# A change to a kernel

A Trainium2 kernel in raw Bass. Each change is traced through the code before it is run; then its result is given, and at the end why.

## The inputs

From the reference program:

~~~python
D_MODEL = 2048
BATCH = 1
SEQ = 256
DEPTH = 1
DEC_BATCH = 8
DEC_SEQ = 1
PAST_LEN = 2048
PAGE_SIZE = 128
HEAD_DIM = 64
N_HEADS_A = 16
N_KV_A = 2
G_A = N_HEADS_A // N_KV_A
N_HEADS_B = 16
D_A = N_HEADS_A * HEAD_DIM
D_B = N_HEADS_B * HEAD_DIM
D_MIX = D_A + D_B
D_IN = D_A + 2 * N_KV_A * HEAD_DIM + 3 * D_B
WINDOW_A = 128
DILATIONS = ((128, 1), (512, 4), (2048, 16))
WINDOW_B_MAX = 2048
ROT_DIM = HEAD_DIM // 4
ROPE_THETA = 500000.0
D_FF = 5632
CONV_W = 3
BLOCK = 128
EPS = 1e-6
NEG = -1e30
kernel_name = 'hymba_swa_sink_dilated_convffn_step'
_drawn_inputs = setup_inputs
def setup_inputs(seed: int = 0) -> dict:
    key = jax.random.key(seed)
    ks = jax.random.split(key, 24)
    def nrm(k, shape, scale):
        return jax.random.normal(k, shape, jnp.float32) * scale
    na = min(WINDOW_A, PAST_LEN)
    nbf = min(WINDOW_B_MAX, PAST_LEN)
    return {
        'x_prompt': nrm(ks[0], (BATCH, SEQ, D_MODEL), 1.0),
        'x_sample': nrm(ks[1], (DEC_BATCH, DEC_SEQ, D_MODEL), 1.0),
        'cache_a_k': nrm(ks[2], (DEPTH, DEC_BATCH, na, N_KV_A, HEAD_DIM), 1.0),
        'cache_a_v': nrm(ks[3], (DEPTH, DEC_BATCH, na, N_KV_A, HEAD_DIM), 1.0),
        'cache_b_k': nrm(ks[4], (DEPTH, DEC_BATCH, nbf, N_HEADS_B, HEAD_DIM), 1.0),
        'cache_b_v': nrm(ks[5], (DEPTH, DEC_BATCH, nbf, N_HEADS_B, HEAD_DIM), 1.0),
        'state_conv': nrm(ks[6], (DEPTH, DEC_BATCH, CONV_W - 1, D_FF), 1.0),
        'w_in': nrm(ks[7], (DEPTH, D_MODEL, D_IN), D_MODEL ** -0.5),
        'w_out': nrm(ks[8], (DEPTH, D_MIX, D_MODEL), D_MIX ** -0.5),
        'attn_sinks': nrm(ks[9], (DEPTH, N_KV_A, G_A), 0.5),
        'g_out_a': 1.0 + nrm(ks[10], (DEPTH, D_A), 0.05),
        'g_out_b': 1.0 + nrm(ks[11], (DEPTH, D_B), 0.05),
        'g_pre_mix': 1.0 + nrm(ks[12], (DEPTH, D_MODEL), 0.05),
        'g_post_mix': 1.0 + nrm(ks[13], (DEPTH, D_MODEL), 0.05),
        'g_pre_ffn': 1.0 + nrm(ks[14], (DEPTH, D_MODEL), 0.05),
        'g_post_ffn': 1.0 + nrm(ks[15], (DEPTH, D_MODEL), 0.05),
        'w_gate': nrm(ks[16], (DEPTH, D_MODEL, D_FF), D_MODEL ** -0.5),
        'w_up': nrm(ks[17], (DEPTH, D_MODEL, D_FF), D_MODEL ** -0.5),
        'conv_w': nrm(ks[18], (DEPTH, CONV_W, D_FF), CONV_W ** -0.5),
        'conv_b': nrm(ks[19], (DEPTH, D_FF), 0.02),
        'w_down': nrm(ks[20], (DEPTH, D_FF, D_MODEL), D_FF ** -0.5),
    }
def setup_inputs(seed=0):
    import zlib
    import numpy as np
    out = dict(_drawn_inputs(seed))
    spreads = {}
    factors = {'attn_sinks': 4.401, 'conv_b': 4.979}
    for name, (base, spread) in spreads.items():
        noise = np.random.default_rng([zlib.crc32(name.encode()), seed]).standard_normal(out[name].shape)
        drawn = base * np.exp(spread * noise) if base else spread * noise
        out[name] = __import__('jax').numpy.asarray(drawn.astype(out[name].dtype))
    for name, factor in factors.items():
        out[name] = (out[name] * factor).astype(out[name].dtype)
    return out
~~~

## The kernel

This version passes the check below. Parts that the changes do not touch are left out, as marked.

~~~python
from contextlib import ExitStack
import numpy as np
import concourse.bass as bass
from concourse import mybir
F32 = mybir.dt.float32
F32R = mybir.dt.float32r
ALU = mybir.AluOpType
ACT = mybir.ActivationFunctionType
AX = mybir.AxisListType
P = 128
D_MODEL, D_FF = 2048, 5632
HD, H_A, KV_A, H_B = 64, 16, 2, 16
SEQ, NDEC, PAST = 256, 8, 2048
TOK = SEQ + NDEC
ROT, THETA, EPS = 16, 500000.0, 1e-6
SCALE = HD ** -0.5
WINDOW_A = 128
DILATIONS = ((128, 1), (512, 4), (2048, 16))
NEG = 1e30
MT = D_MODEL // P
OT = 8
FT = D_FF // P
CH = 1024
RING = 4
G_IN = 17
G_OUT = D_MODEL // 256
G_FF = D_FF // 256
N_IN, N_OUTA, N_OUTB, N_GU, N_DOWN = G_IN * 4, G_OUT * 2, G_OUT * 2, G_FF * 8, 2 * FT
CHUNKS = N_IN + N_OUTA + N_OUTB + N_GU + N_DOWN
SUMS = MT // 2
OUT_V = 5
STEPS = N_IN + N_OUTA
N_ATT = STEPS
B_OUTB = STEPS
B_GU = B_OUTB + N_OUTB
B_DOWN = B_GU + N_GU
KEYS_B = 320
KB = KEYS_B + 1
KA = WINDOW_A + 1
KSPLIT_B = ((0, 128), (128, 256), (256, KB))
KSPLIT_A = ((0, 65), (65, KA))
C_GPM, C_GQM, C_GPF, C_GQF = 0, 16, 32, 48
C_GOUT = 64
C_CW = 80
C_CB = C_CW + 3 * FT
C_ST = C_CB + FT
C_SINK = C_ST + FT * 16
C_SROW = C_SINK + H_A
N_PAR = C_SROW + 1
T_MA, T_MB, T_COS, T_SIN, T_MD = 0, 384, 768, 768 + TOK, 768 + 2 * TOK
N_TAB = T_MD + KB
SWAP = list(range(8, 16)) + list(range(0, 8)) + list(range(16, 32))
def groups_in():
    order = [("kvA", 0, 4)] + [("qA", t, t) for t in range(4)]
    for t in range(4):
        order += [("qB", t, 5 + t), ("kB", t, 9 + t), ("vB", t, 13 + t)]
    return order
GROUPS = groups_in()
GI = {(kind, t): gi for gi, (kind, t, _) in enumerate(GROUPS)}
PAIRS = 16
def group_end(gi):
    return 4 * (gi + 1) if gi < G_IN else N_IN + 2 * (gi - G_IN + 1)
def make_plan():
    plan = {n: [] for n in range(-1, N_ATT + 1)}
    add = lambda n, *s: plan[n].append(s)
    for gi in range(G_IN):
        add(4 * gi + 4, "evac", gi)
    for g in range(G_OUT):
        add(N_IN + 2 * g + 2, "evac", G_IN + g)
    add(2, "ss")
    add(3, "ss2")
    add(5, "vtr", 4)
    add(6, "vdec")
    add(8, "aload")
    for p in range(PAIRS):
        n = 9 + 4 * p
        add(n, "S", p)
        add(n + 1, "R", p)
        add(n + 2, "T", p, 0)
        add(n + 3, "T", p, 1)
        add(n + 5, "O", p)
    add(22, "aS")
    add(24, "aR")
    add(26, "aV")
    add(27, "aO")
    for t in range(4):
        e = 12 * t + 32
        add(e + 1, "vtr", t)
        add(e + 2, "vdx", t)
        for v, steps in enumerate(((-3, -2, 0, 3, 4), (4, 5, 6, 7, 8))):
            for kind, at in zip(("qsel", "bS", "bR", "bV", "bO"), steps):
                add(e + at, kind, 2 * t + v)
    for X, q, n in ((0, 0, 28), (0, 1, 42), (1, 0, 64), (1, 1, 76)):
        add(n, "sq", X, q)
        add(n + 1, "N", X, q)
    add(53, "NF", 0)
    add(78, "NF", 1)
    for j in range(OT):
        add(54 + j, "G", 0, j, j + 1)
    for j in range(0, OT, 2):
        add(79 + j // 2, "G", 1, j, j + 2)
    return plan
PLAN = make_plan()
MISC = [s for n in sorted(PLAN) for s in PLAN[n]
        if s[0] in ("ss", "ss2", "vtr", "vdx", "vdec", "aS", "aR", "aV", "aO", "bS", "bR", "bV", "bO", "N", "NF")]
def misc(kind, *args):
    return MISC.index((kind,) + args)
class Line:
    def __init__(self, eng, sem):
        self.eng, self.sem, self.n, self.at = eng, sem, 0, 0
    def do(self, ins):
        ins.then_inc(self.sem, 1)
        self.n += 1
        return self.n
    def need(self, n):
        self.eng.wait_ge(self.sem, self.at + n)
    def step(self, ins):
        self.need(self.do(ins))
    def loop(self, i, per):
        self.at, self.start, self.per = i * per, self.n, per
    def end(self, trips):
        assert self.n - self.start == self.per
        self.at = 0
        self.n = self.start + trips * self.per
def build(nc, d):
    ctx = ExitStack()
    with ctx:
        def sem(name):
            return ctx.enter_context(nc.semaphore(name))
        def sb(name, shape, dt=F32, into=ctx):
            return into.enter_context(nc.sbuf_tensor(name, shape, dt))
        xT = sb("xT", [P, MT, TOK])
        raw = sb("raw", [P, RING, CH])
        wh = sb("wh", [P, RING, CH], F32R)
        wl = sb("wl", [P, RING, CH], F32R)
        par = sb("par", [P, N_PAR])
        ident = sb("ident", [P, P])
        ones = sb("ones", [P, P])
        eps = sb("eps", [P, 1])
        rB = sb("rB", [P, TOK])
        rms = sb("rms", [P, TOK])
        with ExitStack() as over:
            hh = sb("hh", [P, MT, TOK], F32R, over)
        ysq = sb("ysq", [P, MT, TOK])
        with ExitStack() as over:
            hl = sb("hl", [P, MT, TOK], F32R, over)
        yT = sb("yT", [P, MT, TOK])
        with ExitStack() as att:
            def sa(name, shape, dt=F32):
                return sb(name, shape, dt, att)
# ... lines 151 to 172 left out
            PT = sa("PT", [P, 2, 384])
# ... lines 174 to 178 left out
                xsq = sb("xsq", [P, MT, TOK], F32, a2)
# ... lines 180 to 187 left out
        NU = SEQ + 2 + 3 * NDEC
        with ExitStack() as ffn:
# ... lines 190 to 193 left out
            U = sb("U", [P, 2, NU], F32, ffn)
# ... lines 195 to 200 left out
        def per_head(c):
            return small[:, c:c + 8].rearrange("p (t a b) -> p t a b", t=2, a=2)
        mn, ll, es, rl = (per_head(c) for c in (0, 16, 32, 48))
        oT = (oT0, oT1)
        amn, al, aes, ari = (small[:, c:c + 1] for c in (74, 75, 76, 77))
        bmn, bl = (small[:, c:c + 1] for c in (78, 79))
        bri = [small[:, c:c + 1] for c in (80, 81)]
        sinkn = small[:, 82:82 + H_A + 1]
        ps = ctx.enter_context(nc.psum_tensor("ps", [P, 8, 512], F32))
        B_S, B_T, B_M = 4, 6, 7
        x_landed = [sem(f"x_landed{c}") for c in range(4)]
        gains_landed, par_landed = sem("gains_landed"), sem("par_landed")
        tab_landed = sem("tab_landed")
        raw_landed = [sem(f"raw_landed{c}") for c in range(RING)]
        hi_ready = sem("hi_ready")
        lo_ready = sem("lo_ready")
        weights_used = sem("weights_used")
        xh_ready = sem("xh_ready")
        xl_ready = sem("xl_ready")
        const_ready = sem("const_ready")
        xsq_ready = sem("xsq_ready")
# ... lines 222 to 234 left out
        q_zero = sem("q_zero")
# ... lines 236 to 261 left out
        dve_line, act_line, pool_line = sem("dve_line"), sem("act_line"), sem("pool_line")
        block = ctx.enter_context(nc.Block())
        def chunk(base, i, per, j):
            return i * per + (base + j), (base + j) % RING, i * (per // RING) + (base + j) // RING
        def vn_free(t):
            return 8 + 2 * (t - 2) + 2
        @block.sync
        def _(sp):
            def load(c, src):
                n, slot, _ = c
                if not isinstance(n, int) or n >= RING:
                    sp.wait_ge(lo_ready, n - (RING - 1))
                sp.dma_start(raw[:, slot], src).then_inc(raw_landed[slot], 16)
            sp.dma_start(par[:, 0:C_CW], d["par"][:, 0:C_CW]).then_inc(gains_landed, 16)
            sp.dma_start(xT[:, 0:4], d["x"][:, 0:4]).then_inc(x_landed[0], 16)
            load(chunk(0, 0, 4, 0), d["w_in"][GROUPS[0][2], 0])
            for c in range(1, 4):
                sp.dma_start(xT[:, 4 * c:4 * c + 4], d["x"][:, 4 * c:4 * c + 4]).then_inc(x_landed[c], 16)
                load(chunk(0, 0, 4, c), d["w_in"][GROUPS[0][2], c])
            sp.dma_start(par[:, C_CW:], d["par"][:, C_CW:]).then_inc(par_landed, 16)
            sp.dma_start(ident[:], d["ident"]).then_inc(tab_landed, 16)
            sp.dma_start(tab[:], d["tab"]).then_inc(tab_landed, 16)
            for n in range(4, N_IN):
                load(chunk(n, 0, 4, 0), d["w_in"][GROUPS[n // 4][2], n % 4])
            with sp.Fori(0, (N_OUTA + N_OUTB) // 4) as i:
                for j in range(4):
                    load(chunk(N_IN, i, 4, j), d["w_out"][i * 4 + j])
            for c in range(4):
                load(chunk(B_GU, 0, 8, 2 * c), d["w_gate"][c])
                load(chunk(B_GU, 0, 8, 2 * c + 1), d["w_up"][c])
# ... lines 292 to 299 left out
            for jj in (0, 1, 5, 2, 3, 6, 4, 7):
                sp.wait_ge(out_ready[jj], 1)
                sp.dma_start(d["out_y"][:, 2 * jj:2 * jj + 2], yT[:, 2 * jj:2 * jj + 2]).then_inc(stored, 16)
            sp.wait_ge(stored, 16 * (MT // 2))
        @block.scalar
        def _(act):
            line = Line(act, act_line)
            def split(c):
                n, slot, lap = c
                act.wait_ge(raw_landed[slot], lap * 16 + 16)
                if not isinstance(n, int) or n >= RING:
                    act.wait_ge(weights_used, n - (RING - 1))
                nc.scalar.copy(wh[:, slot], raw[:, slot]).then_inc(hi_ready, 1)
            def free_misc(ins):
                ins.then_inc(misc_free, 1)
            def stage(kind, *a):
# ... lines 316 to 318 left out
                elif kind == "ss2":
                    act.wait_ge(misc_ready, misc(kind, *a) + 1)
                    act.wait_ge(const_ready, 1)
                    free_misc(nc.scalar.activation(rms[:], ps[:, B_M, 0:TOK], ACT.Sqrt, bias=eps[:],
                                                   scale=1.0 / (32 * D_MODEL)))
                elif kind == "vtr":
                    T, = a
# ... lines 326 to 387 left out
                elif kind == "bV":
                    u, = a
                    act.wait_ge(misc_ready, misc(kind, *a) + 1)
                    act.wait_ge(b_rec, u + 1)
                    nc.scalar.activation(oR[:], ps[:, B_M, 0:256], ACT.Copy, scale=bri[u % 2]).then_inc(misc_free, 1)
                elif kind == "bO":
                    u, = a
# ... lines 395 to 402 left out
                elif kind == "sq":
                    X, q = a
                    act.wait_ge(o_taken, 8 * X + 4 * q + 4)
                    act.wait_ge(misc_free, (misc("bO", 4 * q + 3) if X else misc("aO")) + 1)
                    if (X, q) != (0, 0):
                        act.wait_ge(misc_ready, (misc("N", X, 0) if q else misc("N", 0, 1)) + 1)
                    nc.scalar.activation(sq4[:], oT[X][:, 4 * q:4 * q + 4], ACT.Square).then_inc(squares_ready, 1)
                elif kind == "N":
                    X, q = a
                    act.wait_ge(misc_ready, misc(kind, *a) + 1)
                    nc.scalar.copy(part[:, q], ps[:, B_M, 0:TOK]).then_inc(misc_free, 1)
                elif kind == "NF":
                    X, = a
                    act.wait_ge(misc_ready, misc(kind, *a) + 1)
                    nc.scalar.activation(rms[:], ps[:, B_M, 0:TOK], ACT.Sqrt, bias=eps[:],
                                         scale=1.0 / (32 * OT * P)).then_inc(misc_free, 1)
                elif kind == "G":
                    X, j0, j1 = a
                    for j in range(j0, j1):
                        act.wait_ge(o_normed, OT * X + j + 1)
                        dst = hh[:, j] if X else oBh[:, j]
                        nc.scalar.activation(dst, oT[X][:, j], ACT.Copy,
                                             scale=par[:, C_GOUT + 8 * X + j:C_GOUT + 8 * X + j + 1]).then_inc(oh_ready, 1)
            act.wait_ge(const_ready, 1)
            line.do(nc.scalar.activation(small[:, 100:101], eps[:], ACT.Copy))
            act.wait_ge(gains_landed, 16)
            for j in range(MT):
                if j % 4 == 0:
                    act.wait_ge(x_landed[j // 4], 16)
                nc.scalar.activation(hh[:, j], xT[:, j], ACT.Copy,
                                     scale=par[:, C_GPM + j:C_GPM + j + 1]).then_inc(xh_ready, 1)
                if j in (3, 7, 11):
                    split(chunk(0, 0, 4, j // 4))
            for n in range(N_ATT):
                split(chunk(0, 0, 4, n + 3))
                for s in PLAN[n]:
                    stage(*s)
            for s in PLAN[N_ATT]:
                stage(*s)
            act.wait_ge(const_ready, 1)
            line.step(nc.scalar.activation(small[:, 100:101], eps[:], ACT.Sqrt))
            with act.Fori(0, G_OUT // 2) as i:
                line.loop(i, 2)
                for g in range(2):
# ... lines 447 to 449 left out
                    act.wait_ge(ysq_used, i * 2 + (g + 1))
                    nc.scalar.activation(sq[:], yT[:, bass.ds(i * 4 + 2 * g, 2)], ACT.Square).then_inc(ysq_ready, 1)
                    act.wait_ge(ysq_ready, i * 2 + (g + 1))
                    for k in range(2):
# ... lines 454 to 460 left out
            act.wait_ge(sum_ready, 1)
            nc.scalar.activation(rms[:], ps[:, B_M, 0:TOK], ACT.Sqrt, bias=eps[:], scale=1.0 / D_MODEL).then_inc(norm_a, 1)
            for jj in range(MT // 2):
                act.wait_ge(x1_ready, jj + 1)
                for j in (2 * jj, 2 * jj + 1):
                    nc.scalar.activation(hh[:, j], xT[:, j], ACT.Copy,
                                         scale=par[:, C_GPF + j:C_GPF + j + 1]).then_inc(h2h_ready, 1)
                nc.scalar.activation(sqx[:, 2 * jj:2 * jj + 2], xT[:, 2 * jj:2 * jj + 2], ACT.Square).then_inc(sqx_ready, 1)
                if jj:
                    split(chunk(B_GU, 0, 8, jj + 2))
            split(chunk(B_GU, 0, 8, 10))
            act.wait_ge(sum_ready, 2)
            nc.scalar.copy(rms[:], ps[:, B_M, 0:TOK]).then_inc(norm_a, 1)
            split(chunk(B_GU, 0, 8, 11))
            act.wait_ge(sum_ready, 3)
            nc.scalar.activation(rms[:], ps[:, 6, 0:TOK], ACT.Sqrt, bias=eps[:],
                                 scale=1.0 / (32 * D_MODEL)).then_inc(norm_a, 1)
            def ffn_gate(i, at):
# ... lines 479 to 491 left out
                act.wait_ge(g_ready, i + 1)
                nc.scalar.copy(gh[:, bass.ds(i * 2, 2)], up[:]).then_inc(gh_ready, 1)
            ffn_gate(0, 0)
            ffn_gate(1, 1)
# ... lines 496 to 501 left out
            for half in range(2):
# ... lines 503 to 507 left out
                for m in range(8):
                    if m < 7:
                        act.wait_ge(down_done, 7 * half + m + 1)
                    else:
                        act.wait_ge(weights_used, B_DOWN + FT * (half + 1))
                    nc.scalar.activation(ysq[:, 8 * half + m], ps[:, (m + 4) % 8, 0:TOK], ACT.Square).then_inc(ysq2_ready, 1)
            act.wait_ge(sum_ready, 4)
            nc.scalar.activation(rms[:], ps[:, 4, 0:TOK], ACT.Sqrt, bias=eps[:], scale=1.0 / D_MODEL).then_inc(norm_a, 1)
        @block.vector
        def _(dve):
            line = Line(dve, dve_line)
            V = nc.vector
            def split(c):
                n, slot, _ = c
                dve.wait_ge(hi_ready, n + 1)
                V.tensor_tensor(wl[:, slot], raw[:, slot], wh[:, slot].bitcast(F32), ALU.subtract).then_inc(lo_ready, 1)
            def wide(x, n=2):
                return x.unsqueeze(1).to_broadcast([x.shape[0], n, x.shape[1]])
            def rotate(dst, src, n, scale, signal=None):
                cos, sin = wide(tab[:, T_COS:T_COS + TOK], n), wide(tab[:, T_SIN:T_SIN + TOK], n)
                line.do(V.scalar_tensor_tensor(r1[:, 0:n], src, scale, cos, ALU.mult, ALU.mult))
                line.step(V.stream_shuffle(sh[:, 0:n], src, SWAP))
                line.step(V.scalar_tensor_tensor(sh[:, 0:n], sh[:, 0:n], scale, sin, ALU.mult, ALU.mult))
                return V.tensor_tensor(dst, r1[:, 0:n], sh[:, 0:n], ALU.add)
            def evac(gi):
                dve.wait_ge(weights_used, group_end(gi))
                b = 2 * (gi % 2)
                src = ps[:, b:b + 2, 0:TOK]
                if gi >= G_IN:
                    g = gi - G_IN
                    V.tensor_copy(yT[:, 2 * g:2 * g + 2], src).then_inc(evac_done, 1)
                    return
                kind, t, _ = GROUPS[gi]
                if kind == "kvA":
                    line.step(rotate(kA[:].unsqueeze(1), src[:, 0:1], 1, 1.0))
                    line.do(V.tensor_tensor(vT[:, 0], src[:, 1], rB[:], ALU.mult))
                    line.do(V.tensor_copy(kdup[0:64, 0], kA[0:64]))
                    line.do(V.tensor_copy(kdup[64:128, 0], kA[0:64]))
                    line.do(V.tensor_copy(kdup[0:64, 1], kA[64:128]))
                    V.tensor_copy(kdup[64:128, 1], kA[64:128]).then_inc(evac_done, 1)
                elif kind == "qB":
                    dve.wait_ge(scores_ready, 4 * t + 4)
                    rotate(qs[:, t], src, 2, -SCALE).then_inc(evac_done, 1)
                elif kind == "qA":
                    line.step(rotate(qs[:, t], src, 2, -SCALE))
                    kv = t // 2
                    if t == 0:
                        dve.wait_ge(q_zero, 2)
                    for half in range(2):
                        h0 = 8 * kv + 4 * (t % 2) + half
                        for q in range(2):
                            ins = V.tensor_copy(
                                QselA[64 * kv:64 * kv + 64, 144 * q:144 * q + P].rearrange(
                                    "p (j c) -> p j c", c=32)[:, :, h0:h0 + 3:2].rearrange("p j i -> p i j"),
                                qs[64 * half:64 * half + 64, t, :, SEQ + q:TOK:2])
                            if (half, q) != (1, 1):
                                line.do(ins)
                    ins.then_inc(evac_done, 1)
                elif kind == "kB":
                    if t >= 2:
                        dve.wait_ge(scores_ready, 16 + 4 * (t - 2) + 4)
                        dve.wait_ge(qsel_ready, 3 * (2 * t - 2))
                        dve.wait_ge(kv_stored[t % 2], 16)
                    rotate(ks[:, t % 2], src, 2, 1.0).then_inc(evac_done, 1)
                else:
                    dve.wait_ge(v_stored, 16 * (t + 1))
                    dve.wait_ge(misc_ready, (misc("vdx", t - 1) if t else misc("vdec")) + 1)
                    V.tensor_tensor(vT[:], src, wide(rB[:]), ALU.mult).then_inc(evac_done, 1)
            def stage(kind, *a):
                if kind == "evac":
                    evac(*a)
                elif kind == "ss2":
                    dve.wait_ge(misc_free, misc(kind, *a) + 1)
                    dve.wait_ge(misc_ready, misc(kind, *a) + 1)
                    dve.wait_ge(tab_landed, 32)
                    dve.wait_ge(par_landed, 16)
                    line.do(V.tensor_scalar(sinkn, par[:, C_SINK:C_SINK + H_A + 1], -1.0, None, ALU.mult))
                    line.step(V.reciprocal(rB[:], rms[:]))
                    line.do(V.tensor_tensor(tab[:, T_COS:T_COS + TOK], tab[:, T_COS:T_COS + TOK], rB[:], ALU.mult))
                    line.step(V.tensor_tensor(tab[:, T_SIN:T_SIN + TOK], tab[:, T_SIN:T_SIN + TOK], rB[:], ALU.mult))
                elif kind == "S":
                    p, = a
                    m = T_MA if p < 8 else T_MB
                    for h in range(2):
                        hd = 2 * p + h
                        dve.wait_ge(scores_ready, hd + 1)
                        if hd >= 4:
                            dve.wait_ge(pt_ready, hd - 3)
                        init = sinkn[:, hd:hd + 1] if p < 8 else NEG
                        line.do(V.tensor_tensor_reduce(
# ... lines 598 to 607 left out
                elif kind == "R":
# ... lines 609 to 614 left out
                    for h in range(2):
                        x = Sm[:, (2 * p + h) % 4]
                        line.do(V.tensor_scalar(x[:, 0:P], x[:, 0:P], rl[:, p % 2, h, 0:1], None, ALU.mult))
                        V.tensor_scalar(x[:, P:384], x[:, P:384], rl[:, p % 2, h, 1:2], None,
                                        ALU.mult).then_inc(scaled_ready, 1)
                elif kind == "aS":
                    dve.wait_ge(misc_ready, misc(kind, *a) + 1)
                    line.step(V.tensor_reduce(amn, ps[:, B_M, 0:KA], AX.X, ALU.min))
                    line.step(V.tensor_tensor(amn, amn, sinkn[:, H_A:H_A + 1], ALU.min))
                    V.tensor_tensor(aes, amn, par[:, C_SROW:C_SROW + 1], ALU.add).then_inc(a_min, 1)
                    dve.wait_ge(a_exp, 1)
                    line.step(V.tensor_tensor(al, al, aes, ALU.add))
                    line.step(V.reciprocal(ari, al))
                    V.tensor_scalar(aP[:], aP[:], ari, None, ALU.mult).then_inc(a_p, 1)
                elif kind == "aO":
                    dve.wait_ge(misc_ready, misc(kind, *a) + 1)
# ... lines 631 to 655 left out
                elif kind == "G":
                    X, j0, j1 = a
                    for j in range(j0, j1):
                        V.tensor_tensor(oT[X][:, j], oT[X][:, j], rms[:], ALU.mult).then_inc(o_normed, 1)
                    for j in range(j0, j1):
                        dve.wait_ge(o_normed, OT * X + j + 1)
                        dve.wait_ge(oh_ready, OT * X + j + 1)
                        hi, lo = (hh[:, j], hh[:, OT + j]) if X else (oBh[:, j], oBl[:, j])
                        V.scalar_tensor_tensor(lo, oT[X][:, j], par[:, C_GOUT + 8 * X + j:C_GOUT + 8 * X + j + 1],
                                               hi.bitcast(F32), ALU.mult, ALU.subtract).then_inc(o2_ready if X else o1_ready, 1)
            V.memset(eps[:], EPS).then_inc(const_ready, 1)
            V.memset(ones[:], 1.0).then_inc(const_ready, 1)
            dve.wait_ge(gains_landed, 16)
            for j in range(MT):
                dve.wait_ge(xh_ready, j + 1)
                V.scalar_tensor_tensor(hl[:, j], xT[:, j], par[:, C_GPM + j:C_GPM + j + 1],
                                       hh[:, j].bitcast(F32), ALU.mult, ALU.subtract).then_inc(xl_ready, 1)
                if j in (3, 7):
                    split(chunk(0, 0, 4, j // 4))
            for n in range(N_ATT):
                split(chunk(0, 0, 4, n + 2))
                for s in PLAN[n]:
                    stage(*s)
            for s in PLAN[N_ATT]:
                stage(*s)
            with dve.Fori(0, G_OUT // 2) as i:
                for g in range(2):
                    for j in range(2):
                        split(chunk(B_OUTB, i, 4, 2 * g + j + 2))
                    dve.wait_ge(weights_used, i * 4 + (B_OUTB + 2 * g + 2))
                    b = 2 * ((G_IN + G_OUT + g) % 2)
                    y2 = yT[:, bass.ds(i * 4 + 2 * g, 2)]
                    V.tensor_tensor(y2, ps[:, b:b + 2, 0:TOK], y2, ALU.add).then_inc(evac_done, 1)
            dve.wait_ge(norm_a, 1)
            V.reciprocal(rB[:], rms[:]).then_inc(rB_ready, 1)
            dve.wait_ge(rB_ready, 1)
            def low(jj):
                for j in (2 * jj, 2 * jj + 1):
                    dve.wait_ge(h2h_ready, j + 1)
                    V.scalar_tensor_tensor(hl[:, j], xT[:, j], par[:, C_GPF + j:C_GPF + j + 1],
                                           hh[:, j].bitcast(F32), ALU.mult, ALU.subtract).then_inc(h2l_ready, 1)
            dve.wait_ge(yg_ready, G_OUT)
            for jj in range(MT // 2):
# ... lines 699 to 708 left out
            dve.wait_ge(norm_a, 3)
            V.reciprocal(rB[:], rms[:]).then_inc(rB_ready, 1)
            dve.wait_ge(rB_ready, 2)
            def ffn(i, at):
                for j in {0: (), 1: (5,)}.get(at, (2, 3, 4, 5)):
                    split(chunk(B_GU, i, 8, j))
                g = 4 if at == 1 else 0
                dve.wait_ge(weights_used, i * 8 + (B_GU + (7 if at == 0 else 4)))
                dve.wait_ge(state_ready, i + 1)
                line.do(V.tensor_tensor(U[:, :, 2:2 + SEQ], ps[:, g:g + 2, 0:SEQ], wide(rB[:, 0:SEQ]), ALU.mult))
                V.tensor_tensor(U_dec[:, :, :, 2], ps[:, g:g + 2, SEQ:TOK], wide(rB[:, SEQ:TOK]), ALU.mult).then_inc(u_ready, 1)
                if at == 0:
                    dve.wait_ge(weights_used, B_GU + 8)
# ... lines 722 to 776 left out
        def _(pool):
            line = Line(pool, pool_line)
            G = nc.gpsimd
            def stage(kind, *a):
# ... lines 781 to 829 left out
                elif kind == "aload":
                    pool.wait_ge(misc_ready, misc("ss") + 1)
                    G.dma_start(KtA[:], d["ka"]).then_inc(KtA_landed, 16)
                    G.dma_start(VtA[0:64], d["va"]).then_inc(VtA_landed, 16)
                    pool.wait_ge(misc_free, misc("vdec") + 1)
                    G.dma_start(VtA[64:65, 0], vdec[:]).then_inc(VtA_full, 16)
                    line.do(G.memset(VtA[64:65, 1], 0.0))
                    line.do(G.memset(aPT[64:65, P:256], 0.0))
# ... lines 838 to 841 left out
            def load_K(u):
                G.dma_start(Kt[:], d["kb"][u]).then_inc(Kt_landed, 16)
            def load_V(u):
                G.dma_start(Vk[:, 0:2], d["vb"][u, :, 0:2]).then_inc(Vk_landed, 16)
                G.dma_start(Vk[0:64, 2], d["vb"][u, 0:64, 2]).then_inc(Vk_landed, 16)
            def load_vself(u):
                v = u % 2
                G.dma_start(Vk[64:65, 2], v8[:, P * v:P * v + P]).then_inc(Vk_full, 16)
            G.memset(Qsel[:], 0.0).then_inc(q_zero, 1)
            G.memset(QselA[:], 0.0).then_inc(q_zero, 1)
            for c in range(4):
                pool.wait_ge(x_landed[c], 16)
                G.tensor_tensor(xsq[:, 4 * c:4 * c + 4], xT[:, 4 * c:4 * c + 4], xT[:, 4 * c:4 * c + 4],
                                ALU.mult).then_inc(xsq_ready, 1)
            for n in range(N_ATT + 1):
                for s in PLAN[n]:
                    stage(*s)
            def clear_squares():
                G.memset(sqa[:], 0.0).then_inc(ysq_used, 1)
            pool.wait_ge(misc_free, len(MISC))
            clear_squares()
            with pool.Fori(0, G_OUT - 1) as i:
                pool.wait_ge(ysq_ready, i + 1)
                pool.wait_ge(ysq_used, i + 1)
                G.tensor_tensor(sqa[:], sqa[:], sq[:], ALU.add).then_inc(ysq_used, 1)
            pool.wait_ge(sum_ready, 1)
            line.step(G.memset(U[:], 0.0))
            def window(i):
                if not isinstance(i, int) or i > 0:
                    pool.wait_ge(conv_ready, i)
                    pool.wait_ge(u_kept, i)
                G.tensor_copy(U_dec[:, :, :, 0:2],
                              par[:, bass.ds(i * (32) + C_ST, 32)].rearrange("p (k s c) -> p k s c", k=2, c=2)
                              ).then_inc(state_ready, 1)
                pool.wait_ge(u_ready, i + 1)
                line.do(G.tensor_copy(co[:, bass.ds(i * 2, 2), 0:2], U[:, :, SEQ:SEQ + 2]))
                G.tensor_copy(co[:, bass.ds(i * 2, 2), 2:2 + 2 * NDEC].rearrange("p k (s c) -> p k s c", c=2),
                              U_dec[:, :, :, 1:3]).then_inc(u_kept, 1)
# ... lines 880 to 892 left out
            pool.wait_ge(rB_ready, 3)
            pool.wait_ge(down_v, MT)
            for jj in range(OUT_V, MT // 2):
                y2, x2 = yT[:, 2 * jj:2 * jj + 2], xT[:, 2 * jj:2 * jj + 2]
# ... lines 897 to 903 left out
        def _(pe):
            def mm3(out, w, x, xl, start, stop):
                slot, c = w
                a, b = wh[:, slot, c:c + P], wl[:, slot, c:c + P]
                nc.tensor.matmul(out, a, x, start=start, stop=False)
                nc.tensor.matmul(out, a, xl, start=False, stop=False)
                return nc.tensor.matmul(out, b, x, start=False, stop=stop)
            def gemm(c, bank, xh, xl, kt0, first, last, split=None):
                n, slot, _ = c
                pe.wait_ge(lo_ready, n + 1)
                for k in range(4):
                    if split is not None:
                        pe.wait_ge(split, kt0 + k + 1)
                    for m in range(2):
                        ins = mm3(ps[:, bank + m, 0:TOK], (slot, 256 * k + P * m), xh[:, kt0 + k], xl[:, kt0 + k],
                                  first and k == 0, last and k == 3)
                ins.then_inc(weights_used, 1)
                return ins
            def quarter_sums(src, q):
                for j in range(4):
                    ins = nc.tensor.matmul(ps[32 * j:32 * j + 32, B_M, 0:TOK], ones[:, 0:32], src[:, 4 * q + j],
                                           start=q == 0, stop=q == 3)
                return ins
            def take_misc(kind, *a):
                n = misc(kind, *a)
                if n:
                    pe.wait_ge(misc_free, n)
            def stage(kind, *a):
                if kind == "ss":
                    pe.wait_ge(const_ready, 2)
                    for q in range(4):
                        pe.wait_ge(xsq_ready, q + 1)
                        ins = quarter_sums(xsq, q)
                    ins.then_inc(misc_ready, 1)
                elif kind == "ss2":
                    take_misc(kind, *a)
                    nc.tensor.matmul(ps[:, B_M, 0:TOK], ones[:], rms[:], start=True, stop=True).then_inc(misc_ready, 1)
                elif kind == "vdx":
                    t, = a
# ... lines 943 to 947 left out
                elif kind == "vtr":
                    T, = a
                    pe.wait_ge(evac_done, GI[("vB", T) if T < 4 else ("kvA", 0)] + 1)
                    take_misc(kind, *a)
                    w = 2 if T < 4 else 1
# ... lines 953 to 993 left out
                    def v(b, h):
                        c = HD * (t // 2) if p < 8 else P * m + HD * h
                        return vnA[:, b, c:c + HD] if p < 8 else vn[:, t % 2, b, c:c + HD]
                    def out(b, h):
                        return ps[HD * h:HD * h + HD, B_S + b, 384:512]
# ... lines 999 to 1080 left out
            def sum_squares():
                pe.wait_ge(ysq_used, SUMS)
                for k in range(2):
                    nc.tensor.matmul(ps[:, B_M, 0:TOK], ones[:], sqa[:, k], start=k == 0, stop=False)
                pe.wait_ge(ysq_ready, SUMS)
                for k in range(2):
                    ins = nc.tensor.matmul(ps[:, B_M, 0:TOK], ones[:], sq[:, k], start=False, stop=k == 1)
                ins.then_inc(sum_ready, 1)
            for n in range(N_ATT):
                if n < N_IN:
                    gi, c = n // 4, n % 4
                    if c == 0 and gi >= 2:
                        pe.wait_ge(evac_done, gi - 1)
                    gemm(chunk(0, 0, 4, n), 2 * (gi % 2), hh, hl, 4 * c, c == 0, c == 3,
                         xl_ready if gi == 0 else None)
                else:
                    g, c = (n - N_IN) // 2, (n - N_IN) % 2
                    gi = G_IN + g
                    if c == 0:
                        pe.wait_ge(evac_done, gi - 1)
                    if n == N_IN:
                        pe.wait_ge(o1_ready, OT)
# ... lines 1103 to 1105 left out
            for s in PLAN[N_ATT]:
                stage(*s)
            pe.wait_ge(misc_free, len(MISC))
            with pe.Fori(0, G_OUT // 2) as i:
                for g in range(2):
# ... lines 1111 to 1123 left out
            def ffn(i, bank):
                if bank == 0:
                    pe.wait_ge(u_ready, i)
                for c in range(4):
                    gemm(chunk(B_GU, i, 8, c), bank, hh, hl, 4 * c, c == 0, c == 3)
                    if bank and c == 0:
                        pe.wait_ge(norm_a, 2)
                        nc.tensor.matmul(ps[:, 6, 0:TOK], ones[:], rms[:], start=True, stop=True).then_inc(sum_ready, 1)
                pe.wait_ge(up_taken, i)
                for c in range(4):
                    gemm(chunk(B_GU, i, 8, 4 + c), 2, hh, hl, 4 * c, c == 0, c == 3)
# ... lines 1135 to 1175 left out
    tab = np.zeros((P, N_TAB), np.float32)
    q = np.arange(P)[:, None]
    def count(dist):
        return sum(((dist >= 0) & (dist <= w) & (dist % s == 0)).astype(int) for w, s in DILATIONS)
    def cost(c):
        return np.where(c > 0, -np.log(np.maximum(c, 1)), NEG).astype(np.float32)
# ... lines 1182 to 1197 left out
def rows_b_dist():
    dist = set()
    for w, s in DILATIONS:
        dist |= set(range(s, w + 1, s))
    return np.array(sorted(dist, reverse=True))
def kernel(**inputs):
# ... lines 1204 to 1207 left out
    def cols(a, n):
        return np.reshape(a, (n, P)).T
# ... lines 1210 to 1214 left out
    }
    st = v["state_conv"][0].transpose(2, 0, 1).reshape(FT, P, NDEC, 2).transpose(1, 0, 2, 3)
    sinks = v["attn_sinks"][0].reshape(H_A)
    arrays["par"] = asc(np.concatenate([
        cols(v["g_pre_mix"][0], MT), cols(v["g_post_mix"][0], MT), cols(v["g_pre_ffn"][0], MT),
        cols(v["g_post_ffn"][0], MT), cols(v["g_out_a"][0], OT), cols(v["g_out_b"][0], OT),
        *[cols(v["conv_w"][0, j], FT) for j in range(3)], cols(v["conv_b"][0], FT),
        st.reshape(P, FT * 2 * NDEC), np.broadcast_to(sinks, (P, H_A)), np.tile(sinks, NDEC)[:, None],
    ], axis=1))
    w = v["w_in"][0].reshape(4, 4, P, G_IN, 256)
    arrays["w_in"] = asc(w.transpose(3, 0, 2, 1, 4)).reshape(G_IN, 4, P, CH)
    w = v["w_out"][0].reshape(2, 2, 4, P, G_OUT, 256)
    arrays["w_out"] = asc(w.transpose(0, 4, 1, 3, 2, 5)).reshape(4 * G_OUT, P, CH)
    for n in ("w_gate", "w_up"):
# ... lines 1229 to 1246 left out
    d = {n: nc.dram_tensor("in_" + n, a.shape, F32, kind="ExternalInput").ap() for n, a in arrays.items()}
    d.update({n: nc.dram_tensor(n, s, F32, kind="ExternalOutput").ap() for n, s in outs.items()})
# ... lines 1249 to 1265 left out
~~~

## The check

Each version is built for the chip and then run in the instruction-level simulator with its race detector on. The run must end, and the outputs must be finite and agree with the reference within bounds. A version can fail by a data race, a semaphore race, a deadlock, NaN or inf, wrong values, a read of memory that it has not written, or a refusal by the build. The simulator fills memory that was never written with NaN and refuses most reads of bytes that still belong to an earlier tile.

## Change 1, to the kernel above

~~~diff
--- before.py
+++ after.py
@@ -41,13 +41,13 @@
 KSPLIT_A = ((0, 65), (65, KA))
 C_GPM, C_GQM, C_GPF, C_GQF = 0, 16, 32, 48
 C_GOUT = 64
-C_CW = 80
+C_SINK = 80
+C_SROW = C_SINK + H_A
+C_CW = C_SROW + 1
 C_CB = C_CW + 3 * FT
 C_ST = C_CB + FT
-C_SINK = C_ST + FT * 16
-C_SROW = C_SINK + H_A
-N_PAR = C_SROW + 1
-T_MA, T_MB, T_COS, T_SIN, T_MD = 0, 384, 768, 768 + TOK, 768 + 2 * TOK
+N_PAR = C_ST + FT * 16
+T_COS, T_SIN, T_MA, T_MB, T_MD = 0, TOK, 2 * TOK, 2 * TOK + 384, 2 * TOK + 768
 N_TAB = T_MD + KB
 SWAP = list(range(8, 16)) + list(range(0, 8)) + list(range(16, 32))
 def groups_in():
@@ -58,20 +58,27 @@
 GROUPS = groups_in()
 GI = {(kind, t): gi for gi, (kind, t, _) in enumerate(GROUPS)}
 PAIRS = 16
+FIRST = 8
+WARM = 13
+X_PARTS = ((0, 2), (2, 4), (4, 8), (8, 12), (12, 16))
+def part_in(n):
+    return (n % 2, n // 2) if n < FIRST else (n // 4, n % 4)
 def group_end(gi):
+    if gi < 2:
+        return FIRST - 1 + gi
     return 4 * (gi + 1) if gi < G_IN else N_IN + 2 * (gi - G_IN + 1)
 def make_plan():
     plan = {n: [] for n in range(-1, N_ATT + 1)}
     add = lambda n, *s: plan[n].append(s)
     for gi in range(G_IN):
-        add(4 * gi + 4, "evac", gi)
+        add(group_end(gi), "evac", gi)
     for g in range(G_OUT):
         add(N_IN + 2 * g + 2, "evac", G_IN + g)
-    add(2, "ss")
-    add(3, "ss2")
-    add(5, "vtr", 4)
-    add(6, "vdec")
-    add(8, "aload")
+    add(4, "ss")
+    add(5, "ss2")
+    add(8, "vtr", 4)
+    add(9, "vdec")
+    add(9, "aload")
     for p in range(PAIRS):
         n = 9 + 4 * p
         add(n, "S", p)
@@ -208,9 +215,11 @@
         sinkn = small[:, 82:82 + H_A + 1]
         ps = ctx.enter_context(nc.psum_tensor("ps", [P, 8, 512], F32))
         B_S, B_T, B_M = 4, 6, 7
-        x_landed = [sem(f"x_landed{c}") for c in range(4)]
+        x_landed = [sem(f"x_landed{c}") for c in range(len(X_PARTS))]
         gains_landed, par_landed = sem("gains_landed"), sem("par_landed")
-        tab_landed = sem("tab_landed")
+        angles_landed, tab_landed = sem("angles_landed"), sem("tab_landed")
+        half_landed, half_hi, half_lo = sem("half_landed"), sem("half_hi"), sem("half_lo")
+        kv_taken = sem("kv_taken")
         raw_landed = [sem(f"raw_landed{c}") for c in range(RING)]
         hi_ready = sem("hi_ready")
         lo_ready = sem("lo_ready")
@@ -273,16 +282,35 @@
                     sp.wait_ge(lo_ready, n - (RING - 1))
                 sp.dma_start(raw[:, slot], src).then_inc(raw_landed[slot], 16)
             sp.dma_start(par[:, 0:C_CW], d["par"][:, 0:C_CW]).then_inc(gains_landed, 16)
-            sp.dma_start(xT[:, 0:4], d["x"][:, 0:4]).then_inc(x_landed[0], 16)
-            load(chunk(0, 0, 4, 0), d["w_in"][GROUPS[0][2], 0])
-            for c in range(1, 4):
-                sp.dma_start(xT[:, 4 * c:4 * c + 4], d["x"][:, 4 * c:4 * c + 4]).then_inc(x_landed[c], 16)
-                load(chunk(0, 0, 4, c), d["w_in"][GROUPS[0][2], c])
+            def load_x(c):
+                k0, k1 = X_PARTS[c]
+                sp.dma_start(xT[:, k0:k1], d["x"][:, k0:k1]).then_inc(x_landed[c], 16)
+            def load_in(n):
+                g, c = part_in(n)
+                load(chunk(n, 0, 4, 0), d["w_in"][GROUPS[g][2], c])
+            w0 = d["w_in"][GROUPS[0][2], 0]
+            load_x(0)
+            sp.dma_start(raw[:, 0, 0:CH // 2], w0[:, 0:CH // 2]).then_inc(half_landed, 16)
+            load_x(1)
+            sp.dma_start(raw[:, 0, CH // 2:CH], w0[:, CH // 2:CH]).then_inc(raw_landed[0], 16)
+            load_in(1)
+            load_x(2)
+            load_in(2)
+            load_x(3)
+            load_in(3)
+            load_x(4)
+            load_in(4)
+            load_in(5)
+            sp.dma_start(tab[:, 0:2 * TOK], d["tab"][:, 0:2 * TOK]).then_inc(angles_landed, 16)
+            load_in(6)
+            load_in(7)
+            sp.dma_start(ident[:], d["ident"]).then_inc(tab_landed, 16)
+            sp.dma_start(tab[:, 2 * TOK:], d["tab"][:, 2 * TOK:]).then_inc(tab_landed, 16)
+            load_in(8)
+            load_in(9)
             sp.dma_start(par[:, C_CW:], d["par"][:, C_CW:]).then_inc(par_landed, 16)
-            sp.dma_start(ident[:], d["ident"]).then_inc(tab_landed, 16)
-            sp.dma_start(tab[:], d["tab"]).then_inc(tab_landed, 16)
-            for n in range(4, N_IN):
-                load(chunk(n, 0, 4, 0), d["w_in"][GROUPS[n // 4][2], n % 4])
+            for n in range(10, N_IN):
+                load_in(n)
             with sp.Fori(0, (N_OUTA + N_OUTB) // 4) as i:
                 for j in range(4):
                     load(chunk(N_IN, i, 4, j), d["w_out"][i * 4 + j])
@@ -424,17 +452,34 @@
                         nc.scalar.activation(dst, oT[X][:, j], ACT.Copy,
                                              scale=par[:, C_GOUT + 8 * X + j:C_GOUT + 8 * X + j + 1]).then_inc(oh_ready, 1)
             act.wait_ge(const_ready, 1)
-            line.do(nc.scalar.activation(small[:, 100:101], eps[:], ACT.Copy))
+            line.do(nc.scalar.activation(small[:, 100:101], eps[:], ACT.Sqrt))
             act.wait_ge(gains_landed, 16)
-            for j in range(MT):
-                if j % 4 == 0:
-                    act.wait_ge(x_landed[j // 4], 16)
-                nc.scalar.activation(hh[:, j], xT[:, j], ACT.Copy,
-                                     scale=par[:, C_GPM + j:C_GPM + j + 1]).then_inc(xh_ready, 1)
-                if j in (3, 7, 11):
-                    split(chunk(0, 0, 4, j // 4))
+            def high(c):
+                act.wait_ge(x_landed[c], 16)
+                for j in range(*X_PARTS[c]):
+                    nc.scalar.activation(hh[:, j], xT[:, j], ACT.Copy,
+                                         scale=par[:, C_GPM + j:C_GPM + j + 1]).then_inc(xh_ready, 1)
+            def square_x(q):
+                nc.scalar.activation(xsq[:, 4 * q:4 * q + 4], xT[:, 4 * q:4 * q + 4], ACT.Square).then_inc(xsq_ready, 1)
+            high(0)
+            act.wait_ge(half_landed, 16)
+            nc.scalar.copy(wh[:, 0, 0:CH // 2], raw[:, 0, 0:CH // 2]).then_inc(half_hi, 1)
+            high(1)
+            act.wait_ge(raw_landed[0], 16)
+            nc.scalar.copy(wh[:, 0, CH // 2:CH], raw[:, 0, CH // 2:CH]).then_inc(hi_ready, 1)
+            split(chunk(0, 0, 4, 1))
+            high(2)
+            split(chunk(0, 0, 4, 2))
+            square_x(0)
+            square_x(1)
             for n in range(N_ATT):
                 split(chunk(0, 0, 4, n + 3))
+                if n == 0:
+                    high(3)
+                    square_x(2)
+                elif n == 1:
+                    high(4)
+                    square_x(3)
                 for s in PLAN[n]:
                     stage(*s)
             for s in PLAN[N_ATT]:
@@ -523,10 +568,13 @@
                 V.tensor_tensor(wl[:, slot], raw[:, slot], wh[:, slot].bitcast(F32), ALU.subtract).then_inc(lo_ready, 1)
             def wide(x, n=2):
                 return x.unsqueeze(1).to_broadcast([x.shape[0], n, x.shape[1]])
-            def rotate(dst, src, n, scale, signal=None):
+            def rotate(dst, src, n, scale):
                 cos, sin = wide(tab[:, T_COS:T_COS + TOK], n), wide(tab[:, T_SIN:T_SIN + TOK], n)
                 line.do(V.scalar_tensor_tensor(r1[:, 0:n], src, scale, cos, ALU.mult, ALU.mult))
-                line.step(V.stream_shuffle(sh[:, 0:n], src, SWAP))
+                line.do(V.stream_shuffle(sh[:, 0:n], src, SWAP))
+                if n == 1:
+                    V.tensor_tensor(vT[:, 0], ps[:, 1, 0:TOK], rB[:], ALU.mult).then_inc(kv_taken, 1)
+                line.need(line.n)
                 line.step(V.scalar_tensor_tensor(sh[:, 0:n], sh[:, 0:n], scale, sin, ALU.mult, ALU.mult))
                 return V.tensor_tensor(dst, r1[:, 0:n], sh[:, 0:n], ALU.add)
             def evac(gi):
@@ -540,7 +588,6 @@
                 kind, t, _ = GROUPS[gi]
                 if kind == "kvA":
                     line.step(rotate(kA[:].unsqueeze(1), src[:, 0:1], 1, 1.0))
-                    line.do(V.tensor_tensor(vT[:, 0], src[:, 1], rB[:], ALU.mult))
                     line.do(V.tensor_copy(kdup[0:64, 0], kA[0:64]))
                     line.do(V.tensor_copy(kdup[64:128, 0], kA[0:64]))
                     line.do(V.tensor_copy(kdup[0:64, 1], kA[64:128]))
@@ -579,8 +626,7 @@
                 elif kind == "ss2":
                     dve.wait_ge(misc_free, misc(kind, *a) + 1)
                     dve.wait_ge(misc_ready, misc(kind, *a) + 1)
-                    dve.wait_ge(tab_landed, 32)
-                    dve.wait_ge(par_landed, 16)
+                    dve.wait_ge(angles_landed, 16)
                     line.do(V.tensor_scalar(sinkn, par[:, C_SINK:C_SINK + H_A + 1], -1.0, None, ALU.mult))
                     line.step(V.reciprocal(rB[:], rms[:]))
                     line.do(V.tensor_tensor(tab[:, T_COS:T_COS + TOK], tab[:, T_COS:T_COS + TOK], rB[:], ALU.mult))
@@ -588,6 +634,8 @@
                 elif kind == "S":
                     p, = a
                     m = T_MA if p < 8 else T_MB
+                    if p == 0:
+                        dve.wait_ge(tab_landed, 32)
                     for h in range(2):
                         hd = 2 * p + h
                         dve.wait_ge(scores_ready, hd + 1)
@@ -666,18 +714,32 @@
             V.memset(eps[:], EPS).then_inc(const_ready, 1)
             V.memset(ones[:], 1.0).then_inc(const_ready, 1)
             dve.wait_ge(gains_landed, 16)
-            for j in range(MT):
-                dve.wait_ge(xh_ready, j + 1)
-                V.scalar_tensor_tensor(hl[:, j], xT[:, j], par[:, C_GPM + j:C_GPM + j + 1],
-                                       hh[:, j].bitcast(F32), ALU.mult, ALU.subtract).then_inc(xl_ready, 1)
-                if j in (3, 7):
-                    split(chunk(0, 0, 4, j // 4))
+            def low_x(c):
+                for j in range(*X_PARTS[c]):
+                    dve.wait_ge(xh_ready, j + 1)
+                    V.scalar_tensor_tensor(hl[:, j], xT[:, j], par[:, C_GPM + j:C_GPM + j + 1],
+                                           hh[:, j].bitcast(F32), ALU.mult, ALU.subtract).then_inc(xl_ready, 1)
+            low_x(0)
+            dve.wait_ge(half_hi, 1)
+            V.tensor_tensor(wl[:, 0, 0:CH // 2], raw[:, 0, 0:CH // 2], wh[:, 0, 0:CH // 2].bitcast(F32),
+                            ALU.subtract).then_inc(half_lo, 1)
+            low_x(1)
+            dve.wait_ge(hi_ready, 1)
+            V.tensor_tensor(wl[:, 0, CH // 2:CH], raw[:, 0, CH // 2:CH], wh[:, 0, CH // 2:CH].bitcast(F32),
+                            ALU.subtract).then_inc(lo_ready, 1)
+            split(chunk(0, 0, 4, 1))
+            low_x(2)
             for n in range(N_ATT):
                 split(chunk(0, 0, 4, n + 2))
+                if n == 1:
+                    low_x(3)
+                elif n == 2:
+                    low_x(4)
                 for s in PLAN[n]:
                     stage(*s)
             for s in PLAN[N_ATT]:
                 stage(*s)
+            dve.wait_ge(par_landed, 16)
             with dve.Fori(0, G_OUT // 2) as i:
                 for g in range(2):
                     for j in range(2):
@@ -849,16 +911,14 @@
                 G.dma_start(Vk[64:65, 2], v8[:, P * v:P * v + P]).then_inc(Vk_full, 16)
             G.memset(Qsel[:], 0.0).then_inc(q_zero, 1)
             G.memset(QselA[:], 0.0).then_inc(q_zero, 1)
-            for c in range(4):
-                pool.wait_ge(x_landed[c], 16)
-                G.tensor_tensor(xsq[:, 4 * c:4 * c + 4], xT[:, 4 * c:4 * c + 4], xT[:, 4 * c:4 * c + 4],
-                                ALU.mult).then_inc(xsq_ready, 1)
+            pool.wait_ge(q_zero, 2)
             for n in range(N_ATT + 1):
                 for s in PLAN[n]:
                     stage(*s)
             def clear_squares():
                 G.memset(sqa[:], 0.0).then_inc(ysq_used, 1)
             pool.wait_ge(misc_free, len(MISC))
+            pool.wait_ge(par_landed, 16)
             clear_squares()
             with pool.Fori(0, G_OUT - 1) as i:
                 pool.wait_ge(ysq_ready, i + 1)
@@ -910,10 +970,15 @@
                 return nc.tensor.matmul(out, b, x, start=False, stop=stop)
             def gemm(c, bank, xh, xl, kt0, first, last, split=None):
                 n, slot, _ = c
-                pe.wait_ge(lo_ready, n + 1)
+                if isinstance(n, int) and n == 0:
+                    pe.wait_ge(half_lo, 1)
+                else:
+                    pe.wait_ge(lo_ready, n + 1)
                 for k in range(4):
                     if split is not None:
                         pe.wait_ge(split, kt0 + k + 1)
+                    if isinstance(n, int) and n == 0 and k == 2:
+                        pe.wait_ge(lo_ready, 1)
                     for m in range(2):
                         ins = mm3(ps[:, bank + m, 0:TOK], (slot, 256 * k + P * m), xh[:, kt0 + k], xl[:, kt0 + k],
                                   first and k == 0, last and k == 3)
@@ -1086,13 +1151,18 @@
                 for k in range(2):
                     ins = nc.tensor.matmul(ps[:, B_M, 0:TOK], ones[:], sq[:, k], start=False, stop=k == 1)
                 ins.then_inc(sum_ready, 1)
+            pe.wait_ge(const_ready, 2)
+            for k in range(WARM):
+                nc.tensor.matmul(ps[:, 6, 0:P], ones[:], ones[:], start=True, stop=True)
             for n in range(N_ATT):
                 if n < N_IN:
-                    gi, c = n // 4, n % 4
-                    if c == 0 and gi >= 2:
+                    gi, c = part_in(n)
+                    if c == 0 and gi == 2:
+                        pe.wait_ge(kv_taken, 1)
+                    elif c == 0 and gi > 2:
                         pe.wait_ge(evac_done, gi - 1)
                     gemm(chunk(0, 0, 4, n), 2 * (gi % 2), hh, hl, 4 * c, c == 0, c == 3,
-                         xl_ready if gi == 0 else None)
+                         xl_ready if gi < 2 else None)
                 else:
                     g, c = (n - N_IN) // 2, (n - N_IN) % 2
                     gi = G_IN + g
@@ -1218,8 +1288,9 @@
     arrays["par"] = asc(np.concatenate([
         cols(v["g_pre_mix"][0], MT), cols(v["g_post_mix"][0], MT), cols(v["g_pre_ffn"][0], MT),
         cols(v["g_post_ffn"][0], MT), cols(v["g_out_a"][0], OT), cols(v["g_out_b"][0], OT),
+        np.broadcast_to(sinks, (P, H_A)), np.tile(sinks, NDEC)[:, None],
         *[cols(v["conv_w"][0, j], FT) for j in range(3)], cols(v["conv_b"][0], FT),
-        st.reshape(P, FT * 2 * NDEC), np.broadcast_to(sinks, (P, H_A)), np.tile(sinks, NDEC)[:, None],
+        st.reshape(P, FT * 2 * NDEC),
     ], axis=1))
     w = v["w_in"][0].reshape(4, 4, P, G_IN, 256)
     arrays["w_in"] = asc(w.transpose(3, 0, 2, 1, 4)).reshape(G_IN, 4, P, CH)
~~~

### Trace

1. Hunks in order.
   - `par` columns are renumbered: C_SINK=80, C_SROW=96, C_CW=97. `tab` columns are renumbered: cos 0, sin 264, masks from 528.
   - `part_in` and `group_end` interleave groups 0 and 1. `ss`, `ss2`, `vtr 4`, `vdec` and `aload` move in the plan.
   - Five x parts; new semaphores angles_landed, half_landed, half_hi, half_lo and kv_taken.
   - SP loads are reordered, with chunk 0 in halves.
   - ACT: `high`, `square_x`, and a Sqrt warm-up into small[100].
   - DVE: `rotate` carries the vT write. The tab_landed wait moves to S 0 and the par_landed wait to before the Fori. `low_x` is new.
   - Pool: the squares go, and q_zero and par_landed waits arrive.
   - PE: the half_lo wait, 13 matmuls into bank 6, the kv_taken wait, and xl_ready for two groups.
   - Host: `par` concatenation order.

2. Does the `par` layout agree with the host? The gains take 16·4+8+8=80 columns, sinks 80..95, the row sink 96, conv_w 97..228, conv_b from 229, and the state from 273 for 704 columns. The host order is the same. `par[:, 0:C_CW]` now carries the sinks under gains_landed, which DVE waits for before `sinkn`. The copy takes 17 columns, 80..96. That agrees.

3. `tab`: 2·264=528, then 384, 384 and 321 columns, so the regions are disjoint and N_TAB is unchanged. The filling code in shape_tables is partly left out. The two DMAs cover 0:528 and 528:. DVE scales only 0:528, after `angles_landed` 16.

4. Chunk order. n=0..7 gives (0,0),(1,0),(0,1),(1,1),(0,2),(1,2),(0,3),(1,3); n=8 gives (2,0) and n=67 gives (16,3). Group 0 is complete at weights_used 7 and group 1 at 8, matching `group_end`. Group 0 writes banks 0,1 and group 1 banks 2,3, so each `start` clears has_written bits only in its own bank. Per the Trainium skill's PSUM page, first_mm clears one bank over the quadrants written. The interleave keeps both sums.

5. Chunk 0 in halves. raw columns 0:512 land on half_landed and 512:1024 on raw_landed[0]. ACT waits 16 on each before its copy. DVE waits half_hi 1, then hi_ready 1. PE reads columns 256k..256k+255, so k=0,1 stay inside 0:512 behind half_lo 1, and k=2 waits `lo_ready, 1`. Chunk 4 overwrites slot 0 of raw after lo_ready 1. That increment comes from the later of two DVE reads, and the skill's PSUM page calls the VectorE queue strict FIFO. raw_landed[0] then goes 16 to 32, with no other transfer in flight on it.

6. The x parts. `high(0)` and `high(1)` cover tiles 0..3, `high(2)` 4..7, `high(3)` 8..11 and `high(4)` 12..15. `square_x(0)` and `square_x(1)` follow high(2), `square_x(2)` follows high(3), and `square_x(3)` follows high(4). ACT has waited the matching x_landed each time. xsq_ready reaches 4, and PE `ss` waits q+1 per quarter. xsq and xT are SBUF float32, legal for ScalarE.

7. Can the interleave deadlock?
   - ACT n=0: split(3), high(3). n=1: split(4) needs weights_used 1. Gemm 0 needs lo_ready 1 and xl_ready 4, both produced before DVE's loop.
   - ACT n=2 needs weights_used 2; gemm 1 uses tiles 0..3 and lo_ready 2.
   - n=3 needs gemm 2: xl_ready 8 from low_x(2) before the loop, and lo_ready 3 from DVE n=0.
   - Gemm 4 needs xl_ready 12, from DVE n=1 after split(3). Gemm 6 needs 16, from DVE n=2 after split(4), whose hi_ready 5 comes from ACT n=1, followed by high(4).
   - ACT n=4: split(7) needs weights_used 4. Then `ss` is met, all squares already being issued.
   - DVE n=5: `ss2` needs angles_landed, sent before load 6. SP's load 8 needs only lo_ready 5.
   No cycle appears.

8. The first evacuations. DVE n=7 does split(9), needing hi_ready 10 (ACT n=6, weights_used 6), then waits weights_used 7. `rotate` reads bank 0 twice, then vT is read from bank 1 with kv_taken. PE's gemm 8 is the first new write to banks 0,1, and it waits `kv_taken, 1`. The increment is on the last of three PSUM reads in a strict FIFO. `line.need(line.n)` still waits for the shuffle. rB was finished by `line.step` in ss2. The later evac_done increment comes after vT.
   - Gemm 12 waits evac_done 2, which evac 1 gives at n=8. A middle trip, gi=9 at n=36, waits 8; the last group, gi=16 at n=64, waits 15.

9. xsq shares memory in an inner scope. `aload` overwrites possible aliases only after `misc_ready, misc("ss") + 1`, so PE has read ACT's squares by then. Pool's early memsets of Qsel and QselA keep their place, and `q_zero, 2` now holds Pool until both complete. Pool's removed x_landed waits guarded only the removed reads; its late xT reads come behind down_v and the DVE chain.

10. The misc order: ss 4, ss2 5, vtr 8, vdec 9, with `aload` after `vdec` in the list for n=9. Bank 7 turns keep increasing. vtr waits evac_done 1 from DVE n=7, and S 0 at n=9 follows evac 1 at n=8.

11. The moved tab_landed wait. The DVE mask readers start at S 0, where `dve.wait_ge(tab_landed, 32)` stands ahead of them. `ident` is the other transfer on that semaphore. `vtr 4` on PE at n=8 very probably reads it. Formerly evac_done 1 implied tab_landed 32 through DVE's ss2; now `ss2` does not wait for it. DMA completion is not FIFO per issuing engine, by the skill's DMA page, so SP issue order alone does not settle it. Whether PE waits for tab_landed itself lies in the left-out part of `stage`, as does the read of ident. The printed lines show no fault, and it stays the main doubt.

12. par_landed. Conv weights and state are read in the FFN. DVE waits 16 before its Fori and Pool before clear_squares. ACT's gate work follows u_ready from DVE. All are covered.

13. Warm-up: ones is complete at const_ready 2. The bank 6 output is 128 columns, and later bank 6 writers shown are on PE. ACT's Sqrt on eps waits const_ready 1. Six more semaphores are added; the total is not printed.

14. Weighing: layout, halves, interleave and early evacuation all close on printed lines. The riskiest printed access is gemm 8 overwriting banks 0,1, closed by `pe.wait_ge(kv_taken, 1)`. The remaining risk is a data race on ident at vtr 4, if no hidden PE wait exists. The forecast is a pass, with that race as the main alternative.

Verdict before the run: it passes the check (chance of passing: 62 in 100).

### Result

The version passed the check. It also gave the right result on a Trainium2 chip.

## Why change 1 passed

A near version failed with a data race:

~~~text
RaceCondition: Serialization hazard (Pool instruction with Q7 core 4 writing SBUF partitions 64-79 then Pool instruction with Q7 core 0 writing SBUF partitions 64-79): the earlier instruction is Pool instruction #6 and engine Pool is only synchronized with Pool instructions through #4 when the current instruction issues; two Q7 cores both reading, or both writing, the same 16 SBUF partitions at the same time can corrupt data and hang the Pool engine (seen on trn2 hardware). Make the Pool engine wait for the earlier instruction's completion before it issues the current one.
Earlier instruction:
[cut]
~~~

From that version to this one:

~~~diff
--- before.py
+++ after.py
@@ -740,4 +740,5 @@
             for s in PLAN[N_ATT]:
                 stage(*s)
+            dve.wait_ge(par_landed, 16)
             with dve.Fori(0, G_OUT // 2) as i:
                 for g in range(2):
@@ -911,4 +912,5 @@
             G.memset(Qsel[:], 0.0).then_inc(q_zero, 1)
             G.memset(QselA[:], 0.0).then_inc(q_zero, 1)
+            pool.wait_ge(q_zero, 2)
             for n in range(N_ATT + 1):
                 for s in PLAN[n]:
~~~

The easiest break is on Pool. `G.memset(Qsel[:], 0.0)` and `G.memset(QselA[:], 0.0)` are followed by the Pool stages. In the old kernel Pool also computed the squares. Their `xsq_ready` let PE run `ss`, whose increment Pool awaited in `aload` with `pool.wait_ge(misc_ready, misc("ss") + 1)`. So Pool learned through PE that its own early work was finished. Change 1 moves the squares to ScalarE, and that wait no longer says anything about the memsets.

`pool.wait_ge(q_zero, 2)` restores the order before any stage. The near version lacked it. Its message names Pool instruction #6, core 4 writing partitions 64-79, then core 0 writing the same partitions, with Pool synchronized only through #4. The pair is not named. Likely the earlier one is a memset starting at partition 0, and the later one starts at 64, such as `G.memset(VtA[64:65, 1], 0.0)`.

The deciding rule comes from the message: Pool must wait for the earlier instruction before another core writes the same 16 partitions. The Trainium skill's GPSIMD page agrees that consecutive Pool instructions are no barrier between cores.

`dve.wait_ge(par_landed, 16)` orders the later `par` columns with DVE; leaving out that line alone was not run.

The trace in hindsight. The forecast was right, but its reasons only partly reach the real risk. Step 9 cites `q_zero, 2` and says it holds Pool until both memsets complete, which is true. It does not see that the removed squares had ordered Pool with its own memsets through `xsq_ready` and `misc_ready`, nor the hazard of two cores. Step 14 ranks gemm 8 as the riskiest access instead. Steps 3, 11 and 12 rest partly on left-out lines (the table fill, the reads of `ident`, the gate work). The pass settles the doubt of step 11 for the simulator: its race detector found no race on `ident`. The semaphore total of step 13 also proved acceptable to the build.

To carry over. When work is moved off Pool, check whether its semaphore chain also told Pool that its own earlier instructions were complete, and whether later Pool writes with another start partition still have a completion wait before them.
